# A change to a kernel

A Trainium2 kernel in Tile. Each change is traced through the code before it is run; then its result is given, and at the end why.

## The inputs

From the reference program:

~~~python
D_MODEL = 2048
BATCH = 1
SEQ = 512
DEPTH = 1
N_MIXERS = 4
D_FF = 4 * D_MODEL
NORM_EPS = 1e-6
FNET_GROUPS = 8
FNET_GC = D_MODEL // FNET_GROUPS
CONV_WIDTH = 31
GRID_W = 64
NA_HEADS = 16
NA_HEAD_DIM = D_MODEL // NA_HEADS
NA_WIN_H = 8
NA_WIN_W = 16
NA_QCOLS = 16
NA_KBAND = 2 * NA_WIN_W
S5_GC = 16
S5_GROUPS = D_MODEL // S5_GC
S5_STATE = 64
kernel_name = "hybrid_fnet_conformer_natten_s5_encoder"
~~~

The reference program's inputs, by name, type and shape:

~~~text
x: float32 [1, 512, 2048]
mix_norm: float32 [1, 2048]
fnet_w: float32 [1, 2048, 2048]
fnet_b: float32 [1, 2048]
conv_w_in: float32 [0, 2048, 4096]
conv_b_in: float32 [0, 4096]
conv_w_dw: float32 [0, 31, 2048]
conv_b_dw: float32 [0, 2048]
conv_ln_g: float32 [0, 2048]
conv_ln_b: float32 [0, 2048]
conv_w_out: float32 [0, 2048, 2048]
conv_b_out: float32 [0, 2048]
na_w_qkv: float32 [0, 2048, 6144]
na_q_gain: float32 [0, 128]
na_k_gain: float32 [0, 128]
na_rpb: float32 [0, 16, 15, 31]
na_w_o: float32 [0, 2048, 2048]
s5_w_in: float32 [0, 2048, 2048]
s5_a_re: float32 [0, 2, 128, 64]
s5_a_im: float32 [0, 2, 128, 64]
s5_log_dt: float32 [0, 2, 128]
s5_b_re: float32 [0, 2, 128, 64, 16]
s5_b_im: float32 [0, 2, 128, 64, 16]
s5_c_re: float32 [0, 2, 128, 16, 64]
s5_c_im: float32 [0, 2, 128, 16, 64]
s5_d: float32 [0, 128, 16]
s5_w_glu: float32 [0, 2048, 4096]
mlp_norm: float32 [1, 2048]
mlp_w1: float32 [1, 2048, 8192]
mlp_w2: float32 [1, 8192, 2048]
~~~

## The kernel

This version passes the check below.

~~~python
from contextlib import ExitStack
import numpy as np
import concourse.bass as bass
import concourse.tile as tile
from concourse import mybir
from concourse._compat import with_exitstack
F32 = mybir.dt.float32
F32R = mybir.dt.float32r
AF = mybir.ActivationFunctionType
ALU = mybir.AluOpType
P = 128
S = 512
D = 2048
DFF = 8192
G = 8
GC = D // G
EPS = 1e-6
NP = 258
NQ = 256
NT = P + 2 + P
NF = D // P
NE = 8
ZR = 40
AHEAD = 2
WARM = 10
WL0_AFTER = 11
FOLDS = (4, 5, 6, 7)
LOWS = (9, 9)
START = "zxc"
ADDED = (0, 1, 2)
SUM_AT = 5
HIGH0 = (6, 7)
SPLIT_WX = 11
X_COLS = 3
X_SPLIT = 5
HIGH1 = 2
LOW1 = (3, 3)
RAW_V = (0, 2, 4)
ORDERED = (mybir.EngineType.PE, mybir.EngineType.Activation, mybir.EngineType.DVE, mybir.EngineType.Pool)
NU = 64
BLK = 7 * 256
T1, T3, B11, T4, T2, B21, B22, B12 = range(8)
PRODUCTS = (("P1", 0, 0, B11), ("P2", 0, 1, B21), ("P4", 0, 2, T4), ("P6", 1, 2, T2), ("P7", 1, 0, T3), ("P5", 1, 1, T1), ("P3", 1, 3, B22))
ORTHO = 1.0 / float(np.sqrt(S * GC))
_A = np.arange(128)
_B = np.r_[128, 255:128:-1]
_GROUPS = np.arange(G)[:, None] * GC
_COLS = (_GROUPS[:, :, None] + np.stack([_A, _B])[None]).ravel()
_HALF = np.arange(128)
_FIRST = np.r_[_HALF, 128, 256 - _HALF[1:]]
_ORDER = np.r_[_FIRST, S - _FIRST[1:], 256]
_C1 = [("cc", P + 1), ("ss", P - 1)]
_C2 = [("tab", 4 * NT), ("zq", 1), ("sx", 1)]
_C3 = [("ex", G * P)]
def _offsets(parts):
    off, at = {}, 0
    for name, n in parts:
        off[name] = at
        at += n
    return off, at
def _constants():
    c = np.arange(P)
    odd = (c % 2).astype(np.float64)
    cc = np.cos(2 * np.pi * ((c[:, None] * c[None, :]) % GC) / GC)
    cc[0] = 1 - odd
    cc[:, 0] = 1 - odd
    ss = np.sin(2 * np.pi * ((c[:, None] * c[None, :]) % GC) / GC)
    c1 = [cc, odd[:, None], ss[:, 1:]]
    kp = np.r_[_HALF, 128, 0]
    kq = np.r_[128, _HALF[1:]]
    tabs = []
    for t in range(4):
        n = _ORDER.reshape(2, P, 2)[t // 2, :, t % 2, None]
        tabs += [np.cos(2 * np.pi * ((n * kp) % S) / S) * ORTHO, np.sin(2 * np.pi * ((n * kq) % S) / S) * ORTHO]
    zq = np.ones((P, 1))
    zq[0] = 0.0
    sx = np.where((np.arange(P)[:, None] % 16) < G, 1.0, -1.0)
    c2 = [*tabs, zq, sx]
    ex = np.zeros((P, G, P))
    for g in range(G):
        ex[g, g] = odd
        ex[32 + g, g] = odd
    c3 = [ex.reshape(P, G * P)]
    return [np.concatenate(v, 1).astype(np.float32) for v in ([np.eye(P)], c1, c2, c3)]
@with_exitstack
def fnet_mlp_kernel(ctx: ExitStack, tc, xt, xz, g2t, bt, wl, wx, w1, w2, c0, c1, c2, c3, act_d, out):
    nc = tc.nc
    small = ctx.enter_context(tc.tile_pool(name="small", bufs=1))
    wraw = ctx.enter_context(tc.tile_pool(name="wraw", bufs=2))
    wspl = ctx.enter_context(tc.tile_pool(name="wspl", bufs=2))
    tmp = ctx.enter_context(tc.tile_pool(name="tmp", bufs=1))
    mix = ctx.enter_context(tc.tile_pool(name="mix", bufs=2))
    ps = ctx.enter_context(tc.tile_pool(name="ps", bufs=8, space=bass.MemoryType.PSUM))
    keep = ctx.enter_context(tc.tile_pool(name="keep", bufs=1))
    def f32(t):
        return t.bitcast(F32)
    def bank():
        return ps.tile([P, 512], F32, name="ps")
    def load_w(src):
        raw = wraw.tile([P, D], F32, name="raw", tag="raw")
        nc.sync.dma_start(out=raw, in_=src)
        return raw
    def w_tiles():
        hi = wspl.tile([P, D], F32R, name="w_hi", tag="w_hi")
        lo = wspl.tile([P, D], F32R, name="w_lo", tag="w_lo")
        return hi, lo
    def split_w(raw, hi=None, lo=None):
        if hi is None:
            hi, lo = w_tiles()
        nc.scalar.copy(out=hi, in_=raw)
        nc.vector.tensor_tensor(out=lo, in0=raw, in1=f32(hi), op=ALU.subtract)
        return hi, lo
    def mm3(out_ps, l_hi, l_lo, r_hi, r_lo, start, stop):
        nc.tensor.matmul(out_ps, l_hi, r_hi, start=start, stop=False)
        nc.tensor.matmul(out_ps, l_hi, r_lo, start=False, stop=False)
        nc.tensor.matmul(out_ps, l_lo, r_hi, start=False, stop=stop)
    def rsqrt(v, r, y, t):
        nc.scalar.activation(out=t, in_=v, func=AF.Sqrt)
        nc.vector.reciprocal(out=y, in_=t)
        nc.vector.tensor_tensor(out=t, in0=y, in1=y, op=ALU.mult)
        nc.vector.tensor_tensor(out=t, in0=t, in1=v, op=ALU.mult)
        nc.vector.tensor_scalar(out=t, in0=t, scalar1=-0.5, scalar2=1.5, op0=ALU.mult, op1=ALU.add)
        nc.vector.tensor_tensor(out=r, in0=y, in1=t, op=ALU.mult)
        return r
    def in_program_order(first):
        info = mybir.DependencyInfo(mybir.DependencyClass.NoSync, mybir.DependencyReason.DATA)
        ahead = {}
        for ins in nc.cur_bb.bb.instructions[first:]:
            if ins.engine in ORDERED:
                if ins.engine in ahead:
                    tc.add_manual_dep(ins, ahead[ins.engine], info, reason="program order")
                ahead[ins.engine] = ins.name
    start = len(nc.cur_bb.bb.instructions)
    warm = small.tile([P, 1], F32, name="warm")
    nc.vector.memset(warm, 1.0)
    nc.scalar.activation(out=warm, in_=warm, func=AF.Sqrt)
    all_ones = small.tile([P, P], F32, name="all_ones")
    nc.vector.memset(all_ones, 1.0)
    idle_ps = bank()
    for _ in range(WARM):
        nc.tensor.matmul(idle_ps[:, :P], all_ones, all_ones, start=True, stop=True)
    sums = tmp.tile([P, D], F32, name="sums")
    c0_sb = small.tile([P, P + NF], F32, name="c0_sb")
    g2_sb = small.tile([P, NF], F32, name="g2_sb")
    b_sb = small.tile([P, NF], F32, name="b_sb")
    blk_a = ctx.enter_context(tc.tile_pool(name="blk_a", bufs=3, side="right"))
    def columns(n):
        t = blk_a.tile([P, 3602], F32R, name="cols", tag="blk_a")
        at = 0
        def take(w):
            nonlocal at
            at += w
            return t[:, at - w:at]
        return take
    take = [columns(i) for i in range(3)]
    p_hi = [take[0](NP) for g in range(G)]
    p_lo = [take[1](NP) for g in range(G)]
    qs = [take[g // 5](NQ) for g in range(15)] + [take[2](NQ)]
    q_hi, q_lo = qs[:G], qs[G:]
    xs = take[0](NP)
    wxs = take[2](D)
    ph = tc.alloc_tile_pool(name="ph", bufs=1, side="right")
    ph2 = tc.alloc_tile_pool(name="ph2", bufs=2, side="right")
    o1, n1 = _offsets(_C1)
    o2, n2 = _offsets(_C2)
    o3, n3 = _offsets(_C3)
    ident, g1_sb = c0_sb[:, :P], c0_sb[:, P:]
    c1_sb = ph.tile([P, n1], F32, name="c1_sb")
    c2_sb = ph.tile([P, n2], F32, name="c2_sb")
    ex_r = ph.tile([P, G * P], F32R, name="ex_r")
    x3 = [keep.tile([P, 3, S], F32, name="x3", tag="x3", bufs=5) for _ in range(5)]
    x1 = [x3[f // 3][:, f % 3] for f in range(NF - 1)] + [keep.tile([P, S], F32, name="x15", tag="x15")]
    xz_sb = ph.tile([P, 2 * S + 2], F32, name="xz_sb")
    z8 = ph.tile([P, S], F32R, name="z8")
    wx_raw = ph.tile([P, 256], F32, name="wx_raw")
    wx_hi = ph.tile([P, 256], F32R, name="wx_hi")
    wx_lo = ph.tile([P, 256], F32R, name="wx_lo")
    early_raw = []
    nc.sync.dma_start(out=c0_sb, in_=c0)
    nc.scalar.dma_start(out=x1[1], in_=xt[P:2 * P, :])
    for what in START:
        if what == "x":
            nc.sync.dma_start(out=x1[0], in_=xt[0:P, :])
        elif what == "z":
            nc.scalar.dma_start(out=xz_sb[0:ZR], in_=xz)
        elif what == "c":
            nc.sync.dma_start(out=c1_sb, in_=c1)
    for f in range(2, NF):
        nc.sync.dma_start(out=x1[f], in_=xt[f * P:(f + 1) * P, :])
        if f == WL0_AFTER:
            early_raw.append(load_w(wl[0]))
    nc.vector.memset(f32(ex_r), 0.0)
    nc.vector.memset(f32(z8), 0.0)
    nc.gpsimd.memset(f32(wxs), 0.0)
    nc.gpsimd.dma_start(out=ex_r[0:ZR], in_=c3[0:ZR, o3["ex"]:o3["ex"] + G * P])
    for t in [*p_hi, *p_lo, xs]:
        nc.gpsimd.memset(f32(t)[:, 257:NP], 0.0)
    nc.sync.dma_start(out=c2_sb, in_=c2)
    nc.sync.dma_start(out=wx_raw, in_=wx.rearrange("r (b c) -> (r b) c", b=8))
    early_raw.append(load_w(wl[1]))
    ccx = c1_sb[:, o1["cc"]:o1["cc"] + P + 1]
    ssx = c1_sb[:, o1["ss"]:o1["ss"] + P - 1]
    tab = c2_sb[:, o2["tab"]:o2["tab"] + 4 * NT]
    zq = c2_sb[:, o2["zq"]:o2["zq"] + 1]
    sx = c2_sb[:, o2["sx"]:o2["sx"] + 1]
    def chunk(v, t):
        return v.rearrange("p (h k q) -> p h q k", h=2, q=2)[:, t // 2, t % 2]
    H = D // 2
    raw = ph.tile([P, G, 4, 256], F32, name="raw")
    ms = ph.tile([P, 4, G], F32, name="ms")
    ones = ph.tile([P, 2], F32, name="ones")
    nc.vector.memset(ones, 1.0)
    nc.vector.memset(ms, 0.0)
    quads = [wspl.tile([P, D], F32, name=f"sq{i}", tag=("w_hi", "w_lo")[i]) for i in range(2)]
    added = [quads[i // 4][:, i % 4 * S:(i % 4 + 1) * S] for i in range(8)]
    def add_squares(g):
        if g in ADDED:
            i = 2 * ADDED.index(g)
            for k in (0, 1):
                if i + k:
                    nc.vector.tensor_tensor(out=added[0], in0=added[0], in1=added[i + k], op=ALU.add)
    def square_sums():
        vp = bank()[:, :8]
        for t in range(4):
            nc.tensor.matmul(vp[:, 2 * t:2 * t + 2], chunk(added[0], t), ones, start=True, stop=True)
        nc.vector.tensor_copy(out=ms[:, :, ADDED[0]], in_=vp.rearrange("p (t k) -> p t k", k=2)[:, :, 0])
    def transposes(g):
        if g in ADDED:
            return None
        tp = [bank(), bank()]
        for i in range(2):
            for t in range(4):
                o = (t % 2) * 256 + i * P
                nc.tensor.transpose(out=tp[t // 2][:, o:o + P], in_=chunk(x1[2 * g + i], t), identity=ident)
        return tp
    def squares(g, tp):
        if g in ADDED:
            i = 2 * ADDED.index(g)
            for k in (0, 1):
                nc.scalar.activation(out=added[i + k], in_=x1[2 * g + k], func=AF.Square)
            return
        for t in range(4):
            v = tp[t // 2][:, t % 2 * 256:t % 2 * 256 + 256]
            nc.scalar.activation(out=v, in_=v, func=AF.Square, accum_out=ms[:, t, g:g + 1])
    def fold_channels(g):
        xa, xb = x1[2 * g], x1[2 * g + 1]
        s = ph2.tile([P, S], F32, name="s", tag="s")
        ee = ph2.tile([P, S], F32, name="ee")
        oo = ph2.tile([P, S], F32, name="oo")
        ga = g1_sb[:, 2 * g:2 * g + 1]
        nc.scalar.mul(out=s, in_=xb, mul=g1_sb[:, 2 * g + 1:2 * g + 2])
        nc.vector.scalar_tensor_tensor(out=oo, in0=xa, scalar=ga, in1=s, op0=ALU.mult, op1=ALU.subtract)
        zeros = zero_rows() if g == 0 else iter([])
        next(zeros, None)
        nc.vector.scalar_tensor_tensor(out=ee, in0=xa, scalar=ga, in1=s, op0=ALU.mult, op1=ALU.add)
        next(zeros, None)
        return ee, oo
    def zero_rows():
        z0, z1 = xz_sb[0:ZR, 0:S], xz_sb[0:ZR, S:2 * S]
        nc.scalar.mul(out=z1, in_=z1, mul=xz_sb[0:ZR, 2 * S + 1:2 * S + 2])
        nc.vector.scalar_tensor_tensor(
            out=z0, in0=z0, scalar=xz_sb[0:ZR, 2 * S:2 * S + 1], in1=z1, op0=ALU.mult, op1=ALU.subtract
        )
        yield
        nc.scalar.copy(out=z8[0:ZR], in_=z0)
        nc.vector.tensor_tensor(out=z8[32:ZR], in0=z0[32:ZR], in1=f32(z8)[32:ZR], op=ALU.subtract)
        yield
    def channel_dft(g, ee, oo):
        banks = [bank(), bank()]
        for t in range(4):
            o = (t % 2) * 256 + P + 1
            nc.tensor.matmul(banks[t // 2][:, o:o + P - 1], chunk(oo, t), ssx, start=True, stop=True)
        yield
        for t in range(4):
            o = (t % 2) * 256
            pb = banks[t // 2]
            nc.tensor.matmul(pb[:, o:o + P + 1], chunk(ee, t), ccx, start=True, stop=False)
            nc.tensor.matmul(pb[:, o:o + P], chunk(z8, t), ex_r[:, g * P:(g + 1) * P], start=False, stop=True)
        yield banks
    def keep_raw(g, banks):
        for h in range(2):
            copy = nc.vector.tensor_copy if h == 0 and g in RAW_V else nc.scalar.copy
            copy(out=raw[:, g, 2 * h:2 * h + 2], in_=banks[h].rearrange("p (t k) -> p t k", t=2))
    def split_wx():
        nc.scalar.copy(out=wx_hi, in_=wx_raw)
        nc.vector.tensor_tensor(out=wx_lo, in0=wx_raw, in1=f32(wx_hi), op=ALU.subtract)
        for o, part in ((0, wx_hi), (32, wx_hi), (64, wx_lo)):
            nc.gpsimd.dma_start(out=wxs[o:o + 2 * G].rearrange("r (b c) -> r b c", b=8), in_=part)
    def scale_tables():
        mv = ph.tile([P, 4], F32, name="mv")
        nc.vector.reduce_sum(out=mv, in_=ms, axis=mybir.AxisListType.X)
        nc.vector.tensor_scalar(out=mv, in0=mv, scalar1=1.0 / D, scalar2=EPS, op0=ALU.mult, op1=ALU.add)
        r1 = rsqrt(mv, *(ph.tile([P, 4], F32, name=f"{v}1") for v in ("r", "y", "t")))
        for t in (1, 0, 2, 3):
            ts = tab[:, t * NT:(t + 1) * NT]
            if t % 3:
                nc.vector.tensor_scalar(out=ts, in0=ts, scalar1=r1[:, t:t + 1], scalar2=None, op0=ALU.mult)
            else:
                nc.scalar.mul(out=ts, in_=ts, mul=r1[:, t:t + 1])
    def parity_products(lhs, lo, width):
        bk = bank()
        outs = bk[:, 0:width], bk[:, width:2 * width]
        for odd in (1, 0):
            for t in (odd, 3 - odd):
                nc.tensor.matmul(outs[odd], lhs(t), tab[:, t * NT + lo:t * NT + lo + width], start=t < 2, stop=t >= 2)
        return outs
    def cos_columns(even, odd, tag="ee"):
        full = ph2.tile([P, NP], F32, name="full", tag=tag)
        nc.vector.tensor_tensor(out=full[:, 0:P], in0=even[:, 0:P], in1=odd[:, 0:P], op=ALU.add)
        nc.vector.tensor_tensor(out=full[:, P + 1:256], in0=even[:, 1:P], in1=odd[:, 1:P], op=ALU.subtract)
        nc.vector.tensor_tensor(
            out=full[:, P:257:P], in0=even[:, P:P + 2], in1=odd[:, P:P + 2], op=ALU.subtract
        )
        return full[:, :257]
    def sin_columns(even, odd):
        full = ph2.tile([P, NP], F32, name="full", tag="oo")
        nc.vector.tensor_tensor(out=full[:, 0:P], in0=odd, in1=even, op=ALU.add)
        nc.vector.tensor_tensor(out=full[:, P:256], in0=odd, in1=even, op=ALU.subtract)
        return full[:, :256]
    def odd_columns(odd_ps):
        odd = ph2.tile([P, P + 2], F32, name="odd", tag="odd", bufs=4)[:, :odd_ps.shape[1]]
        nc.scalar.copy(out=odd, in_=odd_ps)
        return odd
    def position_dft(g):
        cp = parity_products(lambda t: raw[:, g, t, 0:P], 0, P + 2)
        sp = parity_products(lambda t: raw[:, g, t, P:], P + 2, P)
        return cp, sp
    def position_columns(cp, sp):
        c_odd, s_odd = odd_columns(cp[1]), odd_columns(sp[1])
        return cos_columns(cp[0], c_odd), sin_columns(sp[0], s_odd)
    def position_split(g, fp, fq):
        nc.scalar.copy(out=p_hi[g][:, :257], in_=fp)
        nc.scalar.mul(out=q_hi[g], in_=fq, mul=zq)
        nc.vector.tensor_tensor(out=p_lo[g][:, :257], in0=fp, in1=f32(p_hi[g])[:, :257], op=ALU.subtract)
        nc.vector.scalar_tensor_tensor(out=q_lo[g], in0=fq, scalar=zq, in1=f32(q_hi[g]), op0=ALU.mult, op1=ALU.subtract)
    def fold_parts(raw_w, n):
        fw = sums[:, n % 2 * H:(n % 2 + 1) * H]
        nc.vector.tensor_tensor(out=fw, in0=raw_w[:, :H], in1=raw_w[:, H:], op=ALU.add)
        yield
        nc.vector.tensor_tensor(out=raw_w[:, :H], in0=raw_w[:, :H], in1=raw_w[:, H:], op=ALU.subtract)
        yield fw, raw_w[:, :H]
    def fold(f):
        if f < NF:
            return list(fold_parts(load_w(wl[f]), f))[1]
        return None
    def split_high(hi, src, parts=(0, 1)):
        w = src[0].shape[1]
        for i in parts:
            nc.scalar.copy(out=hi[:, i * w:(i + 1) * w], in_=src[i])
    def split_low(src, hi, lo, i):
        w = src[0].shape[1]
        cs = slice(i * w, (i + 1) * w)
        nc.vector.tensor_tensor(out=lo[:, cs], in0=src[i], in1=f32(hi[:, cs]), op=ALU.subtract)
    channels = {}
    pending = {}
    folded = {}
    w_split = {}
    folds = [fold_parts(v, n) for n, v in enumerate(early_raw)]
    def fold_step(i):
        v = next(folds[i // 2])
        if i % 2:
            folded[i // 2] = v
    def fillers(g):
        if g == SPLIT_WX:
            split_wx()
        for i in range(4):
            if g == FOLDS[i]:
                fold_step(i)
        if g == HIGH0[0]:
            w_split[0] = w_tiles()
        for i in range(2):
            if g == HIGH0[i]:
                split_high(w_split[0][0], folded[0], (i,))
        for i in range(2):
            if g == LOWS[i]:
                split_low(folded[0], *w_split[0], i)
    channels[0] = fold_channels(0)
    tps = {0: transposes(0)}
    dft0 = channel_dft(0, *channels.pop(0))
    next(dft0)
    tps[1] = transposes(1)
    for g in range(G):
        if g and g + 1 < G:
            tps[g + 1] = transposes(g + 1)
        if g + 1 < G:
            channels[g + 1] = fold_channels(g + 1)
        squares(g, tps.pop(g))
        if g == G - 1:
            scale_tables()
        if g >= AHEAD:
            keep_raw(g - AHEAD, pending.pop(g - AHEAD))
        add_squares(g)
        if g == SUM_AT and ADDED:
            square_sums()
        *_, pending[g] = dft0 if g == 0 else channel_dft(g, *channels.pop(g))
        fillers(g)
    fillers(8)
    for g in sorted(pending)[:-1]:
        keep_raw(g, pending.pop(g))
    fillers(9)
    banks_f = (bank(), bank())
    def linear_p(f, gs, mp):
        hi, lo = w_split[f]
        for g in gs:
            cs = slice(g * P, (g + 1) * P)
            mm3(mp[:, :NP], hi[:, cs], lo[:, cs], p_hi[g], p_lo[g], g == 0, False)
    def linear_x(f, mp):
        nc.tensor.matmul(mp[:, :NP], wxs[:, f * P:(f + 1) * P], xs, start=False, stop=True)
    def linear_q(f, gs, mq):
        hi, lo = w_split[f]
        for g in gs:
            cs = slice(H + g * P, H + (g + 1) * P)
            mm3(mq[:, :NQ], hi[:, cs], lo[:, cs], q_hi[g], q_lo[g], g == 0, g == G - 1)
    mp, mq = banks_f
    xcol = ph.tile([P, 4, 16, G], F32, name="xcol")
    src = raw[:, :, :, P].rearrange("p g t -> p t g").unsqueeze(2)
    pend = {g: position_dft(g) for g in range(2)}
    cols = {}
    for g in range(G + 1):
        if g < G:
            cols[g] = position_columns(*pend.pop(g))
        if g == 0:
            keep_raw(G - 1, pending.pop(G - 1))
            nc.vector.tensor_copy(out=xcol, in_=src.broadcast_to([P, 4, 16, G]))
        fillers(g + 10)
        if g == HIGH1:
            w_split[1] = w_tiles()
            split_high(w_split[1][0], folded[1], (0,))
        if g == HIGH1 + 1:
            split_high(w_split[1][0], folded[1], (1,))
        for i in range(2):
            if g == LOW1[i]:
                split_low(folded[1], *w_split[1], i)
        if g:
            position_split(g - 1, *cols.pop(g - 1))
        if g == X_COLS:
            full = cos_columns(even, odd_columns(odd), "s")
        if g == X_SPLIT:
            nc.scalar.mul(out=xs[:, :257], in_=full, mul=sx)
            nc.vector.scalar_tensor_tensor(
                out=xs[32:64, :257], in0=full[32:64], scalar=sx[32:64], in1=f32(xs)[32:64, :257], op0=ALU.mult, op1=ALU.subtract
            )
        if g + 2 < G:
            pend[g + 2] = position_dft(g + 2)
        if g == 0:
            even, odd = parity_products(lambda t: xcol[:, t].rearrange("p a b -> p (a b)"), 0, P + 2)
        if g:
            linear_p(0, [g - 1], mp)
            linear_q(0, [g - 1], mq)
        if g == G:
            linear_x(0, mp)
    nc.sync.dma_start(out=g2_sb, in_=g2t)
    nc.sync.dma_start(out=b_sb, in_=bt)
    ph2.release()
    ph.release()
    blk_b = ctx.enter_context(tc.tile_pool(name="blk_b", bufs=5, side="right"))
    def block(i):
        return (blk_a if i % 8 < 3 else blk_b).tile(
            [P, 2 * BLK], F32R, name="blk", tag="blk_a" if i % 8 < 3 else "blk_b"
        )
    total = bank()
    pairs = [None] * 8
    sq = [None] * NF
    def square(f):
        if f % 4 == 0:
            tile4 = mix.tile([P, 4, S], F32, name="sq", tag="mix")
            sq[f:f + 4] = [tile4[:, i] for i in range(4)]
        nc.scalar.activation(out=sq[f], in_=x1[f], func=AF.Square)
    def add_square(f):
        for t in range(4):
            nc.tensor.matmul(
                total[:, 2 * t:2 * t + 2], sq[f][:, t * P:(t + 1) * P], all_ones[:, :2],
                start=f == 0 and t == 0, stop=f == NF - 1 and t == 3, skip_group_check=True,
            )
    def split_pos(f):
        if f % 2 == 0:
            pairs[f // 2] = block(f // 2 + 3)
        o = (B21 if f % 2 else B11) * 256
        hi, lo = (pairs[f // 2][:, k * BLK + o:k * BLK + o + S] for k in range(2))
        nc.scalar.mul(out=hi, in_=x1[f], mul=g2_sb[:, f:f + 1])
        yield
        nc.vector.scalar_tensor_tensor(out=lo, in0=x1[f], scalar=g2_sb[:, f:f + 1], in1=f32(hi), op0=ALU.mult, op1=ALU.subtract)
        yield
    def sub(out, a, b):
        return nc.vector.tensor_tensor(out=out, in0=a, in1=b, op=ALU.subtract)
    def add(out, a, b):
        return nc.vector.tensor_tensor(out=out, in0=a, in1=b, op=ALU.add)
    def combined(t):
        return t[:, :6].rearrange("p (a b) k -> p a (b k)", a=2)[:, :, :S]
    def make_pair(i):
        t = mix.tile([P, 8, 256], F32, name="halves", tag="mix")
        for f in (2 * i, 2 * i + 1):
            to = t[:, B21:B22 + 1] if f % 2 else t[:, B11:B12 + 1:B12 - B11]
            nc.scalar.mul(out=to, in_=x1[f].rearrange("p (t k) -> p t k", t=2), mul=g2_sb[:, f:f + 1])
        sub(t[:, T1:T3 + 1], t[:, B12].unsqueeze(1).broadcast_to([P, 2, 256]), t[:, B11:B22 + 1:B22 - B11])
        sub(t[:, T2], t[:, B11], t[:, T3])
        sub(t[:, T4], t[:, B21], t[:, T2])
        hi, lo = (combined(pairs[i][:, k * BLK:(k + 1) * BLK].rearrange("p (s k) -> p s k", k=256)) for k in range(2))
        yield
        nc.scalar.copy(out=hi, in_=combined(t))
        yield
        sub(lo, combined(t), f32(hi))
        yield
    def evacuate(f, mp, mq):
        bf = b_sb[:, f:f + 1]
        xx = x1[f]
        both = bass.AP(tensor=mp.tensor, offset=mp.offset, ap=[mp.ap[0], (1, 2), (1, 256)])
        xv = xx.rearrange("p (t k) -> p t k", t=2)
        yield nc.vector.scalar_tensor_tensor(out=xv, in0=both, scalar=bf, in1=xv, op0=ALU.add, op1=ALU.add)
        yield nc.vector.tensor_tensor(out=xx[:, 1:256], in0=xx[:, 1:256], in1=mq[:, 1:256], op=ALU.subtract)
        yield nc.vector.tensor_tensor(out=xx[:, 256:511], in0=xx[:, 256:511], in1=mq[:, 1:256], op=ALU.add)
    raws = {}
    quads_of = {}
    def load_unit(n):
        if n < NU:
            raws[n] = load_w(w1[n])
    def prepare(n):
        if n >= NU:
            return
        if n < 4:
            quads_of[n] = split_w(raws.pop(n))
            return
        r = raws.pop(n).rearrange("p (s k) -> p s k", s=4)
        c = sums.rearrange("p (s k) -> p s k", s=4)
        hi = [keep.tile([P, 3, S], F32R, name="a_hi", tag="x3", bufs=5), wspl.tile([P, 4, S], F32R, name="b_hi", tag="w_hi")]
        lo = [keep.tile([P, 3, S], F32R, name="a_lo", tag="x3", bufs=5), wspl.tile([P, 4, S], F32R, name="b_lo", tag="w_lo")]
        nc.scalar.copy(out=hi[0], in_=r[:, :3])
        sub(c[:, 0], r[:, 3], r[:, 0])
        add(c[:, 2], c[:, 0], r[:, 2])
        add(c[:, 1], r[:, 3], r[:, 2])
        sub(c[:, 3], r[:, 1], c[:, 2])
        yield
        nc.scalar.copy(out=hi[1], in_=c)
        sub(lo[0], r[:, :3], f32(hi[0]))
        sub(lo[1], c, f32(hi[1]))
        quads_of[n] = hi, lo
        yield
    def multiply_plain(n, banks):
        hi, lo = quads_of.pop(n)
        for i, parts in enumerate(((0, 1), (3, 2))):
            for v in range(2):
                if n == 0:
                    banks[i, v] = bank()
                for k in range(2):
                    for j, part in enumerate(parts):
                        o = part * S + (2 * k + v) * P
                        b = pairs[2 * n + k]
                        at = (B21 if j else B11) * 256
                        mm3(
                            banks[i, v], hi[:, o:o + P], lo[:, o:o + P], b[:, at:at + S], b[:, BLK + at:BLK + at + S],
                            n == 0 and k == 0 and j == 0, n == 3 and k == 1 and j == 1,
                        )
    def multiply(n, banks):
        hi, lo = quads_of.pop(n)
        u = n % 4
        for name, part, slot, mov in PRODUCTS:
            if u == 0:
                banks[name] = bank()
            for v in range(2):
                out_ps = banks[name][:, v * 256:(v + 1) * 256]
                for k in range(2):
                    cs = slice((2 * k + v) * P, (2 * k + v + 1) * P)
                    w_hi, w_lo = hi[part][:, slot, cs], lo[part][:, slot, cs]
                    b = pairs[2 * u + k]
                    m_hi, m_lo = b[:, mov * 256:(mov + 1) * 256], b[:, BLK + mov * 256:BLK + (mov + 1) * 256]
                    first, end = u == 0 and k == 0, u == 3 and k == 1
                    for i, (w, m) in enumerate(((w_hi, m_hi), (w_hi, m_lo), (w_lo, m_hi))):
                        nc.tensor.matmul(
                            out_ps, w, m, start=first and v == 0 and i == 0, stop=end and v == 1 and i == 2, skip_group_check=True
                        )
    def first_copy(banks, act):
        nc.scalar.copy(out=act[:, 0], in_=banks["P1"])
    def gather(banks, act):
        c11, c21, c22, c12 = (act[:, i] for i in range(4))
        add(c12, banks["P6"], c11)
        add(c11, banks["P2"], c11)
        add(c22, banks["P7"], c12)
        add(c21, banks["P4"], c22)
        add(c12, banks["P5"], c12)
        add(c22, banks["P5"], c22)
        add(c12, banks["P3"], c12)
    def gather_plain(banks, act, r2):
        for i in range(2):
            for v in range(2):
                o = v * 256
                to = act[:, 1:3, o:o + 256] if i else act[:, 0:4:3, o:o + 256]
                two = [t.rearrange("p (t k) -> p t k", t=2) for t in (banks[i, v], r2)]
                nc.vector.scalar_tensor_tensor(out=to, in0=two[0], scalar=0.0, in1=two[1], op0=ALU.max, op1=ALU.mult)
    def activate(p, act, r2):
        for h in range(2 if p else 0):
            v = act[:, 2 * h:2 * h + 2].rearrange("p s (t k) -> p (s t) k", t=2)
            rr = r2[:, h * 256:(h + 1) * 256].unsqueeze(1).broadcast_to([P, 4, 256])
            nc.vector.scalar_tensor_tensor(out=v, in0=v, scalar=0.0, in1=rr, op0=ALU.max, op1=ALU.mult)
        nc.scalar.activation(out=act, in_=act, func=AF.Square)
        nc.scalar.dma_start(out=act_d[p].rearrange("p (s k) -> p s k", s=4), in_=act)
    folded[2] = fold(2)
    for f in range(NF):
        if f:
            mp, mq = bank(), bank()
            gs = range(G)
            linear_p(f, gs, mp)
            linear_x(f, mp)
            linear_q(f, gs, mq)
        if f > 1:
            add_square(f - 2)
        n = f + 2
        if n < NF:
            w_split[n] = w_tiles()
            split_high(w_split[n][0], folded[n])
        if f == NF - 1:
            list(prepare(0))
        ev = evacuate(f, mp, mq)
        for i in range(2):
            next(ev)
            if n < NF:
                split_low(folded[n], *w_split[n], i)
        for _ in ev:
            pass
        pos = split_pos(f) if f < 10 else iter([])
        next(pos, None)
        square(f)
        nc.sync.dma_start(out=out[f * P:(f + 1) * P, :], in_=x1[f])
        if f + 3 < NF:
            folded[f + 3] = fold(f + 3)
        next(pos, None)
        if f == NF - 3:
            load_unit(0)
            load_unit(1)
    add_square(NF - 2)
    add_square(NF - 1)
    load_unit(2)
    def norm_scale():
        v, r, y, t = (small.tile([P, 4], F32, name=f"n{i}") for i in range(4))
        nc.vector.tensor_scalar(
            out=v, in0=total[:, 0:8:2], scalar1=1.0 / D, scalar2=EPS, op0=ALU.mult, op1=ALU.add
        )
        rsqrt(v, r, y, t)
        wide = sums[:, :S]
        nc.scalar.copy(out=wide.rearrange("p (t k) -> p t k", t=4), in_=r.unsqueeze(2).broadcast_to([P, 4, P]))
        yield
        across = bank()
        for i in range(4):
            cs = slice(i * P, (i + 1) * P)
            nc.tensor.matmul(across[:, cs], wide[:, cs], ident, start=True, stop=True)
        r2 = keep.tile([P, S], F32, name="r2")
        nc.scalar.copy(out=r2, in_=across)
        yield r2
    loaded = {}
    ready = {}
    def load_act(p, t=None):
        if p < 16:
            loaded[p] = mix.tile([P, 4, S], F32, name="a_raw", tag="mix") if t is None else t
            nc.scalar.dma_start(out=loaded[p], in_=act_d[p].rearrange("p (s k) -> p s k", s=4))
    def split_act(p):
        if p >= 16:
            return
        src = loaded.pop(p)
        hi, lo = (block(2 * p + k + 3)[:, :4 * S].rearrange("p (s k) -> p s k", s=4) for k in range(2))
        nc.scalar.copy(out=hi, in_=src)
        sub(lo, src, f32(hi))
        ready[p] = hi, lo
    def positions(t, k):
        v = k % 2 * 256
        return t[:, 0:4:3, v:v + 256] if k < 2 else t[:, 1:3, v:v + 256]
    split2 = {}
    NG = 64
    def load2(m):
        if m < NG:
            raws[m] = load_w(w2[m])
    def prepare2(m):
        if m < NG:
            split2[m] = split_w(raws.pop(m))
    banks, act = {}, None
    done = None
    norm = norm_scale()
    for n in range(NU):
        p, u = divmod(n, 4)
        if n:
            load_unit(n + 2)
        if n == NU - 2:
            load2(0)
        if n == NU - 1:
            load2(1)
            load_act(0, mix.tile([P, 4, S], F32, name="a_raw", tag="mix"))
            load_act(1, sums.rearrange("p (s k) -> p s k", s=4))
        unit = prepare(n + 1)
        next(unit, None)
        if p:
            multiply(n, banks)
        else:
            multiply_plain(n, banks)
        if p and u == 3:
            act = mix.tile([P, 4, S], F32, name="act", tag="mix")
            first_copy(banks, act)
        next(unit, None)
        if n < 2:
            for f in ((10, 11), (12, 13, 14, 15))[n]:
                list(split_pos(f))
        if n == 0:
            next(norm)
        if n == 1:
            r2 = next(norm)
        if not p:
            for _ in zip(make_pair(2 * n), make_pair(2 * n + 1)):
                pass
        if n == NU - 1:
            prepare2(0)
            split_act(0)
            split_act(1)
        if u == 0 and done:
            activate(*done, r2)
            done = None
        if u == 3:
            if p:
                gather(banks, act)
            else:
                act = mix.tile([P, 4, S], F32, name="act", tag="mix")
                gather_plain(banks, act, r2)
            done = p, act
    activate(*done, r2)
    for m in range(NG):
        e, dp = divmod(m, 8)
        load2(m + 2)
        if dp in (0, 2):
            load_act(2 * e + 2 + dp // 2)
        prepare2(m + 1)
        if dp in (4, 6):
            split_act(2 * e + 2 + dp // 2 - 2)
        hi, lo = split2.pop(m)
        yp = [bank(), bank()]
        last = m == NG - 1
        order = [(k, u) for u in range(2) for k in range(8)] if last else [(k, u) for k in range(8) for u in range(2)]
        for k, u in order:
            cs = slice(k * 256 + u * P, k * 256 + (u + 1) * P)
            a_hi, a_lo = (positions(t, k % 4) for t in ready[2 * e + k // 4])
            mm3(yp[u], hi[:, cs], lo[:, cs], a_hi, a_lo, k == 0, k == 7)
        ys = keep.tile([P, 3, S], F32, name="ys", tag="x3", bufs=5)
        for u in range(2):
            nc.scalar.copy(out=ys[:, u], in_=yp[u])
            if last:
                nc.gpsimd.dma_start(out=out[(2 * dp + u) * P:(2 * dp + u + 1) * P, :], in_=ys[:, u], accum_op=ALU.add)
        if not last:
            to = out[2 * dp * P:(2 * dp + 2) * P, :].rearrange("(u p) s -> p u s", p=P)
            nc.gpsimd.dma_start(out=to, in_=ys[:, :2], accum_op=ALU.add)
    in_program_order(start)
def _quads(w):
    q = w.reshape(4, 2, 2, P, 16, 2, 2, P).transpose(4, 0, 3, 5, 2, 1, 6, 7)
    q = np.stack([q[:, :, :, 0, 0], q[:, :, :, 0, 1], q[:, :, :, 1, 1], q[:, :, :, 1, 0]], 3)
    return q.reshape(NU, P, D)
def kernel(**inputs):
    import concourse.bacc as bacc
    from concourse.bass_utils import run_bass_kernel_spmd
    x = np.asarray(inputs["x"])[0]
    wf = np.asarray(inputs["fnet_w"])[0][:, _COLS]
    w1 = np.asarray(inputs["mlp_w1"])[0][_COLS]
    w2 = np.asarray(inputs["mlp_w2"])[0][:, _COLS]
    g1 = np.asarray(inputs["mix_norm"])[0]
    xt = x.T[:, _ORDER]
    wf4 = wf.reshape(G, GC, NF, P)
    c0, c1, c2, c3 = _constants()
    xz = np.zeros((ZR, 2 * S + 2), x.dtype)
    for o in (0, 32):
        xz[o:o + G] = np.concatenate([xt[0::GC], xt[128::GC], g1[0::GC, None], g1[128::GC, None]], 1)
    arrays = {
        "xt": xt[_COLS],
        "xz": xz,
        "g2t": np.asarray(inputs["mlp_norm"])[0][_COLS].reshape(NF, P).T,
        "bt": np.asarray(inputs["fnet_b"])[0][_COLS].reshape(NF, P).T,
        "wl": np.stack([wf4[:, _A], wf4[:, _B]]).transpose(3, 2, 0, 1, 4).reshape(NF, P, D),
        "wx": np.concatenate([wf[0::GC], wf[128::GC]]),
        "w1": _quads(w1),
        "w2": w2.reshape(NE, 8, P, 8, 256).transpose(0, 3, 2, 1, 4).reshape(NE * 8, P, D),
        "c0": np.concatenate([c0, g1[_COLS].reshape(NF, P).T], 1),
        "c1": c1,
        "c2": c2,
        "c3": c3,
    }
    arrays = {f"in_{k}": np.ascontiguousarray(v) for k, v in arrays.items()}
    nc = bacc.Bacc("TRN2", target_bir_lowering=False, num_devices=1, dynamic_dma_scratch_size=4096)
    args = [
        nc.dram_tensor(k, v.shape, mybir.dt.from_np(v.dtype), kind="ExternalInput").ap()
        for k, v in arrays.items()
    ]
    args.append(nc.dram_tensor("act_d", (16, P, D), F32).ap())
    args.append(nc.dram_tensor("out_0", (D, S), F32, kind="ExternalOutput").ap())
    with tile.TileContext(nc) as tc:
        fnet_mlp_kernel(tc, *args)
    res = run_bass_kernel_spmd(nc, [arrays], core_ids=[0]).results[0]["out_0"]
    full = np.empty((S, D), np.float32)
    full[np.ix_(_ORDER, _COLS)] = res.T
    return full[None]
~~~

## The check

Each version is built for the chip and then run in the instruction-level simulator with its race detector on. The run must end, and the outputs must be finite and agree with the reference within bounds. A version can fail by a data race, a semaphore race, a deadlock, NaN or inf, wrong values, a read of memory that it has not written, or a refusal by the build. The simulator fills memory that was never written with NaN and refuses most reads of bytes that still belong to an earlier tile. Tile gives a tile its slot at its first write; tiles of one tag take their slots in the order in which the code first writes them, while other ready work may be reordered; a deadlock over slots is found when the kernel is built.

## Change 1, to the kernel above

~~~diff
--- before.py
+++ after.py
@@ -19,7 +19,6 @@
 NQ = 256
 NT = P + 2 + P
 NF = D // P
-NE = 8
 ZR = 40
 AHEAD = 2
 WARM = 10
@@ -38,9 +37,16 @@
 RAW_V = (0, 2, 4)
 ORDERED = (mybir.EngineType.PE, mybir.EngineType.Activation, mybir.EngineType.DVE, mybir.EngineType.Pool)
 NU = 64
+RUNS = [(1, 0, 1), (2, 0, 2), (3, 0, 3)] + [(p, 4 * j + p, 4) for j in range(3) for p in range(4)]
+RUNS += [(0, 12, 4), (1, 13, 3), (2, 14, 2), (3, 15, 1)]
+UNITS2 = [(i, p, q, q == at, q == at + n - 1) for i, (p, at, n) in enumerate(RUNS) for q in range(at, at + n)]
 BLK = 7 * 256
 T1, T3, B11, T4, T2, B21, B22, B12 = range(8)
+U1, U3, U2, U4, A11, A21, A22, A12 = range(8)
+PRODUCTS2 = (("P1", 0, 0, A11), ("P2", 0, 1, A21), ("P4", 0, 2, U4), ("P6", 1, 2, U2), ("P7", 1, 0, U3), ("P5", 1, 1, U1), ("P3", 1, 3, A22))
 PRODUCTS = (("P1", 0, 0, B11), ("P2", 0, 1, B21), ("P4", 0, 2, T4), ("P6", 1, 2, T2), ("P7", 1, 0, T3), ("P5", 1, 1, T1), ("P3", 1, 3, B22))
+ROW_AT = [61, 62, 63, 64, 66, 67, 69, 70] + [NU + 4 * (q - 4) + 8 + 2 * k for q in range(4, 16) for k in range(2)]
+ASIDE_AT = (NU + 46, NU + 50, NU + 54, NU + 57)
 ORTHO = 1.0 / float(np.sqrt(S * GC))
 _A = np.arange(128)
 _B = np.r_[128, 255:128:-1]
@@ -83,7 +89,7 @@
     c3 = [ex.reshape(P, G * P)]
     return [np.concatenate(v, 1).astype(np.float32) for v in ([np.eye(P)], c1, c2, c3)]
 @with_exitstack
-def fnet_mlp_kernel(ctx: ExitStack, tc, xt, xz, g2t, bt, wl, wx, w1, w2, c0, c1, c2, c3, act_d, out):
+def fnet_mlp_kernel(ctx: ExitStack, tc, xt, xz, g2t, bt, wl, wx, w1, w2, c0, c1, c2, c3, act_d, acc_d, out):
     nc = tc.nc
     small = ctx.enter_context(tc.tile_pool(name="small", bufs=1))
     wraw = ctx.enter_context(tc.tile_pool(name="wraw", bufs=2))
@@ -512,10 +518,10 @@
     raws = {}
     quads_of = {}
     def load_unit(n):
-        if n < NU:
-            raws[n] = load_w(w1[n])
+        if n < 2 * NU:
+            raws[n] = load_w(w1[n] if n < NU else w2[n - NU])
     def prepare(n):
-        if n >= NU:
+        if n >= 2 * NU:
             return
         if n < 4:
             quads_of[n] = split_w(raws.pop(n))
@@ -550,23 +556,21 @@
                             banks[i, v], hi[:, o:o + P], lo[:, o:o + P], b[:, at:at + S], b[:, BLK + at:BLK + at + S],
                             n == 0 and k == 0 and j == 0, n == 3 and k == 1 and j == 1,
                         )
-    def multiply(n, banks):
+    def multiply(n, banks, blocks, products, opening, closing):
         hi, lo = quads_of.pop(n)
-        u = n % 4
-        for name, part, slot, mov in PRODUCTS:
-            if u == 0:
+        for name, part, slot, mov in products:
+            if opening:
                 banks[name] = bank()
             for v in range(2):
                 out_ps = banks[name][:, v * 256:(v + 1) * 256]
-                for k in range(2):
+                for k, b in enumerate(blocks):
                     cs = slice((2 * k + v) * P, (2 * k + v + 1) * P)
                     w_hi, w_lo = hi[part][:, slot, cs], lo[part][:, slot, cs]
-                    b = pairs[2 * u + k]
                     m_hi, m_lo = b[:, mov * 256:(mov + 1) * 256], b[:, BLK + mov * 256:BLK + (mov + 1) * 256]
-                    first, end = u == 0 and k == 0, u == 3 and k == 1
+                    first, end = opening and v == 0 and k == 0, closing and v == 1 and k == 1
                     for i, (w, m) in enumerate(((w_hi, m_hi), (w_hi, m_lo), (w_lo, m_hi))):
                         nc.tensor.matmul(
-                            out_ps, w, m, start=first and v == 0 and i == 0, stop=end and v == 1 and i == 2, skip_group_check=True
+                            out_ps, w, m, start=first and i == 0, stop=end and i == 2, skip_group_check=True
                         )
     def first_copy(banks, act):
         nc.scalar.copy(out=act[:, 0], in_=banks["P1"])
@@ -592,7 +596,9 @@
             rr = r2[:, h * 256:(h + 1) * 256].unsqueeze(1).broadcast_to([P, 4, 256])
             nc.vector.scalar_tensor_tensor(out=v, in0=v, scalar=0.0, in1=rr, op0=ALU.max, op1=ALU.mult)
         nc.scalar.activation(out=act, in_=act, func=AF.Square)
-        nc.scalar.dma_start(out=act_d[p].rearrange("p (s k) -> p s k", s=4), in_=act)
+        for v in range(2):
+            to = act_d[2 * p + v].rearrange("q (s k) -> q s k", s=4)
+            nc.scalar.dma_start(out=to, in_=act[:, :, v * 256:(v + 1) * 256])
     folded[2] = fold(2)
     for f in range(NF):
         if f:
@@ -619,7 +625,9 @@
         pos = split_pos(f) if f < 10 else iter([])
         next(pos, None)
         square(f)
-        nc.sync.dma_start(out=out[f * P:(f + 1) * P, :], in_=x1[f])
+        p, h, v = f // 4, f % 4 // 2, f % 2
+        to = out[p].rearrange("q (s v k) -> q s v k", s=4, v=2)[:, :, v]
+        nc.sync.dma_start(out=to[:, 1:3] if h else to[:, 0:4:3], in_=x1[f].rearrange("q (t k) -> q t k", t=2))
         if f + 3 < NF:
             folded[f + 3] = fold(f + 3)
         next(pos, None)
@@ -645,54 +653,87 @@
         r2 = keep.tile([P, S], F32, name="r2")
         nc.scalar.copy(out=r2, in_=across)
         yield r2
-    loaded = {}
-    ready = {}
-    def load_act(p, t=None):
-        if p < 16:
-            loaded[p] = mix.tile([P, 4, S], F32, name="a_raw", tag="mix") if t is None else t
-            nc.scalar.dma_start(out=loaded[p], in_=act_d[p].rearrange("p (s k) -> p s k", s=4))
-    def split_act(p):
-        if p >= 16:
-            return
-        src = loaded.pop(p)
-        hi, lo = (block(2 * p + k + 3)[:, :4 * S].rearrange("p (s k) -> p s k", s=4) for k in range(2))
+    rows = {}
+    mixed = [None] * 32
+    def load_row(k):
+        rows[k] = mix.tile([P, 8, 256], F32, name="row", tag="mix")
+        nc.sync.dma_start(out=rows[k][:, A11:], in_=act_d[k].rearrange("q (s k) -> q s k", s=4))
+    def make_row(k):
+        t = rows.pop(k)
+        sub(t[:, U1:U3 + 1], t[:, A12].unsqueeze(1).broadcast_to([P, 2, 256]), t[:, A11:A22 + 1:2])
+        sub(t[:, U2], t[:, A11], t[:, U3])
+        sub(t[:, U4], t[:, A21], t[:, U2])
+        yield
+        mixed[k] = block(k + 11)
+        hi, lo = (mixed[k][:, i * BLK:(i + 1) * BLK] for i in range(2))
+        src = t[:, :A12].rearrange("p s k -> p (s k)")
         nc.scalar.copy(out=hi, in_=src)
+        yield
         sub(lo, src, f32(hi))
-        ready[p] = hi, lo
-    def positions(t, k):
-        v = k % 2 * 256
-        return t[:, 0:4:3, v:v + 256] if k < 2 else t[:, 1:3, v:v + 256]
-    split2 = {}
-    NG = 64
-    def load2(m):
-        if m < NG:
-            raws[m] = load_w(w2[m])
-    def prepare2(m):
-        if m < NG:
-            split2[m] = split_w(raws.pop(m))
+        yield
+    KEPT = (("P1", "P4", "P7", "P6"), ("P2", "P5", "P3"))
+    def parts_of(p):
+        yield acc_d[p][:, :4 * S]
+        yield acc_d[p][:, 4 * S:]
+    def put_aside(p, banks, anew):
+        tiles = [mix.tile([P, 4, S], F32, name="aside", tag="mix") for _ in KEPT]
+        for name, *_ in PRODUCTS2:
+            for t, names in zip(tiles, KEPT):
+                if name in names:
+                    nc.scalar.copy(out=t[:, names.index(name)], in_=banks[name])
+        for t, names, to in zip(tiles, KEPT, parts_of(p)):
+            src = t[:, :len(names)].rearrange("p s k -> p (s k)")
+            if anew:
+                nc.gpsimd.dma_start(out=to, in_=src)
+            else:
+                nc.gpsimd.dma_start(out=to, in_=src, accum_op=ALU.add)
+    def load_aside(p):
+        tiles = [mix.tile([P, 4, S], F32, name="aside", tag="mix") for _ in KEPT]
+        for t, names, src in zip(tiles, KEPT, parts_of(p)):
+            nc.sync.dma_start(out=t[:, :len(names)].rearrange("p s k -> p (s k)"), in_=src)
+        return tiles
+    def add_out(p, t):
+        nc.gpsimd.dma_start(out=out[p], in_=t.rearrange("p s k -> p (s k)"), accum_op=ALU.add)
+    def gather_aside(p, tiles):
+        (c11, c21, c22, c12), (b2, b5, b3) = ([t[:, i] for i in range(len(names))] for t, names in zip(tiles, KEPT))
+        add(c12, c12, c11)
+        add(c11, c11, b2)
+        add(c22, c22, c12)
+        add(c21, c21, c22)
+        add(c12, c12, b5)
+        add(c22, c22, b5)
+        add(c12, c12, b3)
+        add_out(p, tiles[0])
     banks, act = {}, None
     done = None
     norm = norm_scale()
-    for n in range(NU):
+    loads = {ROW_AT[k] - 1: k for k in range(32)}
+    makes = {ROW_AT[k]: k for k in range(32)}
+    asides = {}
+    for n in range(2 * NU):
         p, u = divmod(n, 4)
         if n:
             load_unit(n + 2)
-        if n == NU - 2:
-            load2(0)
-        if n == NU - 1:
-            load2(1)
-            load_act(0, mix.tile([P, 4, S], F32, name="a_raw", tag="mix"))
-            load_act(1, sums.rearrange("p (s k) -> p s k", s=4))
+        if n in loads:
+            load_row(loads[n])
         unit = prepare(n + 1)
         next(unit, None)
-        if p:
-            multiply(n, banks)
+        if n >= NU:
+            i, p, q, opening, closing = UNITS2[n - NU]
+            final = i >= len(RUNS) - 4
+            multiply(n, banks, mixed[2 * q:2 * q + 2], PRODUCTS2, opening, closing)
         else:
-            multiply_plain(n, banks)
-        if p and u == 3:
+            opening, closing, final = u == 0, u == 3, p > 0
+            if p:
+                multiply(n, banks, pairs[2 * u:2 * u + 2], PRODUCTS, opening, closing)
+            else:
+                multiply_plain(n, banks)
+        if closing and final:
             act = mix.tile([P, 4, S], F32, name="act", tag="mix")
             first_copy(banks, act)
         next(unit, None)
+        row = make_row(makes[n]) if n in makes else iter([])
+        next(row, None)
         if n < 2:
             for f in ((10, 11), (12, 13, 14, 15))[n]:
                 list(split_pos(f))
@@ -700,53 +741,44 @@
             next(norm)
         if n == 1:
             r2 = next(norm)
-        if not p:
+        if n < 4:
             for _ in zip(make_pair(2 * n), make_pair(2 * n + 1)):
                 pass
-        if n == NU - 1:
-            prepare2(0)
-            split_act(0)
-            split_act(1)
-        if u == 0 and done:
+        if n <= NU and u == 0 and done:
             activate(*done, r2)
             done = None
-        if u == 3:
+        list(row)
+        if closing and n < NU:
             if p:
                 gather(banks, act)
             else:
                 act = mix.tile([P, 4, S], F32, name="act", tag="mix")
                 gather_plain(banks, act, r2)
             done = p, act
-    activate(*done, r2)
-    for m in range(NG):
-        e, dp = divmod(m, 8)
-        load2(m + 2)
-        if dp in (0, 2):
-            load_act(2 * e + 2 + dp // 2)
-        prepare2(m + 1)
-        if dp in (4, 6):
-            split_act(2 * e + 2 + dp // 2 - 2)
-        hi, lo = split2.pop(m)
-        yp = [bank(), bank()]
-        last = m == NG - 1
-        order = [(k, u) for u in range(2) for k in range(8)] if last else [(k, u) for k in range(8) for u in range(2)]
-        for k, u in order:
-            cs = slice(k * 256 + u * P, k * 256 + (u + 1) * P)
-            a_hi, a_lo = (positions(t, k % 4) for t in ready[2 * e + k // 4])
-            mm3(yp[u], hi[:, cs], lo[:, cs], a_hi, a_lo, k == 0, k == 7)
-        ys = keep.tile([P, 3, S], F32, name="ys", tag="x3", bufs=5)
-        for u in range(2):
-            nc.scalar.copy(out=ys[:, u], in_=yp[u])
-            if last:
-                nc.gpsimd.dma_start(out=out[(2 * dp + u) * P:(2 * dp + u + 1) * P, :], in_=ys[:, u], accum_op=ALU.add)
-        if not last:
-            to = out[2 * dp * P:(2 * dp + 2) * P, :].rearrange("(u p) s -> p u s", p=P)
-            nc.gpsimd.dma_start(out=to, in_=ys[:, :2], accum_op=ALU.add)
+        elif closing and final:
+            gather(banks, act)
+            add_out(p, act)
+        elif closing:
+            put_aside(p, banks, i < 4)
+        if n in ASIDE_AT:
+            asides[n] = load_aside(ASIDE_AT.index(n))
+        if n - 1 in asides:
+            gather_aside(ASIDE_AT.index(n - 1), asides.pop(n - 1))
     in_program_order(start)
 def _quads(w):
     q = w.reshape(4, 2, 2, P, 16, 2, 2, P).transpose(4, 0, 3, 5, 2, 1, 6, 7)
     q = np.stack([q[:, :, :, 0, 0], q[:, :, :, 0, 1], q[:, :, :, 1, 1], q[:, :, :, 1, 0]], 3)
     return q.reshape(NU, P, D)
+def _quads2(w):
+    q = w.reshape(16, 2, 2, P, 4, 2, 2, P).transpose(0, 4, 3, 5, 1, 2, 6, 7)
+    q = np.stack([q[:, :, :, 0, 0], q[:, :, :, 0, 1], q[:, :, :, 1, 1], q[:, :, :, 1, 0]], 3)
+    return q.reshape(16, 4, P, D)[[u[2] for u in UNITS2], [u[1] for u in UNITS2]]
+def assemble(res):
+    c = res.reshape(4, P, 4, 2, 256)
+    full = np.empty((S, D), np.float32)
+    rows = np.stack([np.stack([c[:, :, 0], c[:, :, 3]], 3), np.stack([c[:, :, 1], c[:, :, 2]], 3)], 1)
+    full[np.ix_(_ORDER, _COLS)] = rows.transpose(0, 1, 3, 2, 4, 5).reshape(D, S).T
+    return full
 def kernel(**inputs):
     import concourse.bacc as bacc
     from concourse.bass_utils import run_bass_kernel_spmd
@@ -769,7 +801,7 @@
         "wl": np.stack([wf4[:, _A], wf4[:, _B]]).transpose(3, 2, 0, 1, 4).reshape(NF, P, D),
         "wx": np.concatenate([wf[0::GC], wf[128::GC]]),
         "w1": _quads(w1),
-        "w2": w2.reshape(NE, 8, P, 8, 256).transpose(0, 3, 2, 1, 4).reshape(NE * 8, P, D),
+        "w2": _quads2(w2),
         "c0": np.concatenate([c0, g1[_COLS].reshape(NF, P).T], 1),
         "c1": c1,
         "c2": c2,
@@ -781,11 +813,10 @@
         nc.dram_tensor(k, v.shape, mybir.dt.from_np(v.dtype), kind="ExternalInput").ap()
         for k, v in arrays.items()
     ]
-    args.append(nc.dram_tensor("act_d", (16, P, D), F32).ap())
-    args.append(nc.dram_tensor("out_0", (D, S), F32, kind="ExternalOutput").ap())
+    args.append(nc.dram_tensor("act_d", (32, P, D // 2), F32).ap())
+    args.append(nc.dram_tensor("acc_d", (4, P, 7 * S), F32).ap())
+    args.append(nc.dram_tensor("out_0", (4, P, D), F32, kind="ExternalOutput").ap())
     with tile.TileContext(nc) as tc:
         fnet_mlp_kernel(tc, *args)
     res = run_bass_kernel_spmd(nc, [arrays], core_ids=[0]).results[0]["out_0"]
-    full = np.empty((S, D), np.float32)
-    full[np.ix_(_ORDER, _COLS)] = res.T
-    return full[None]
+    return assemble(res)[None]
~~~

### Trace

1. Hunks in order.
   - Constants: `NE` goes. `RUNS`, `UNITS2`, the U/A slot names, `PRODUCTS2`, `ROW_AT` and `ASIDE_AT` come.
   - The signature gains `acc_d`. `act_d` becomes (32, P, 1024) and `out` becomes (4, P, 2048).
   - `load_unit` and `prepare` run to 128 units. They touch tags `raw`, `x3`, `w_hi`, `w_lo` and the tile `sums`.
   - `multiply` takes blocks, products, opening and closing. It touches seven PSUM banks.
   - `activate` stores two halves. The x1 store to `out` gets a new layout.
   - `load_act`, `split_act`, `positions` and the w2 loop go. `load_row`, `make_row`, `put_aside`, `load_aside`, `gather_aside` and `add_out` come, all on tag `mix`, with `mixed` on `blk_a`/`blk_b`.
   - The main loop runs 128 trips. `_quads2` and `assemble` are host code.

2. Does `UNITS2` cover each (p, q) once? The first three runs give 1+2+3 = 6, twelve runs of 4 give 48, and the tail gives 4+3+2+1 = 10, so 64. For p=1: q 0, then 1-4, 5-8, 9-12, then 13-15. For p=3: 0-2, 3-6, 7-10, 11-14, 15. There are 19 runs. `final = i >= len(RUNS) - 4` picks i = 15..18, and `i < 4` picks the first run of p = 1, 2, 3, 0. Coverage is right.

3. Are rows made before use? Unit 64 reads `mixed[0:2]`, made at 61 and 62. Unit 66 reads q=1, made at 63 and 64. Unit 69 reads q=2 (66, 67). Unit 73 reads q=3 (69, 70). Unit 77 reads q=4 (72, 74). Unit 121 reads q=15 (116, 118). Every read follows its maker.

4. Are the block slots free? `block(k + 11)` with k=0 gives 11 % 8 = 3, the `blk_b` slot of `pairs[0]`, last read at n=60; it is made at 61, after that multiply. `mixed[8]` at 72 replaces `mixed[0]`, last read at n=70. q=5 at 76 replaces q=1, last read at 74. q=15 at 116 replaces q=11, last read at 114. This rotation closes.

5. Is the algebra preserved? `t[:, A11:A22+1:2]` is slots 4 and 6, so U1 = A12-A11 and U3 = A12-A22. U2 = A11-U3 and U4 = A21-U2 match the T forms. `:A12` is 7·256 = `BLK`. In `_quads2`, dff splits as (q, half, k, P), which matches `act_d[2 * p + v]` holding both halves for one v; the transpose puts h_out and h_in at axes 3 and 4, as the stack expects. `gather_aside` forms c12 = P6+P1, c11 = P1+P2, c22 = P7+c12, c21 = P4+c22, the same as `gather`. Values agree.

6. Are the new transfers shaped and placed legally? The x1 store has [P, 2, 256] on both sides. `acc_d[p]` splits into 2048 and 1536 columns, matching 4·512 and 3·512. The accumulating DMAs are issued from gpsimd, and the Trainium skill's DMA page ties accumulation to that path. No DMA touches PSUM: the banks go through `nc.scalar.copy` first. The `mix` slot is still 8 KiB, since `row` is 8·256·4 bytes like `halves`.

7. Does tag `mix`, with `bufs=2`, have a slot for each first write? Trace from n=59.
   - n=59: act(14) gets a slot at `first_copy`.
   - n=60: `load_row(0)` takes the other slot; `activate` then reads act(14) for the last time and stores it.
   - n=61: `load_row(1)` takes act(14)'s slot after that store. `make_row(0)` frees row 0.
   - n=62: `load_row(2)` takes row 0's slot. `make_row(1)` frees row 1.
   - n=63: `load_row(3)` takes row 1's slot. Rows 2 and 3 now hold both slots.
   Still in n=63, u=3 and p=15, so `closing and final` is true: `act = mix.tile(...)`, then `first_copy(banks, act)`, a ScalarE copy that is act(15)'s first write. It needs a third slot.

8. Can anything free one before `first_copy`? Row 2 is freed only after `make_row(2)`, whose reads include `nc.scalar.copy(out=hi, in_=src)` and `sub(lo, src, f32(hi))`. In n=63 the text calls `first_copy` first; `row = make_row(makes[n])` comes after `next(unit, None)`, and its copy comes in `list(row)`. Row 3 is made at n=64, later still.

9. Could the scheduler move the row's copy ahead of `first_copy`? `in_program_order(start)` chains every Activation instruction to the preceding one, since `ORDERED` contains `mybir.EngineType.Activation`. So the row copy depends on `first_copy`. Could act(15) take its slot before row 3? Tiles of one tag are first written in code order, and `load_row(3)` is traced at the top of n=63. Neither escape exists. The cycle is: `first_copy` → slot of row 2 → row 2's ScalarE copy → program order → `first_copy`.

10. Is there a second place? At n=66, `load_row(5)` holds one slot until 67. `put_aside(2, ...)` at the end of n=66 writes P1 into its first tile and then P2 into its second. The second needs either row 5's slot, freed by ScalarE work in n=67, or the first tile's slot, freed only after its P4, P6 and P7 copies. All of those are later in the ScalarE chain. This is the same kind of cycle, independent of the first.

11. PSUM during `put_aside`: seven product banks are read by ScalarE, and the next opening run takes banks as each copy ends. `PRODUCTS2` order matches the copy order, with one bank of the eight spare, so this rotates without a cycle.

12. Ranking: the slot cycle at n=63 holds on every schedule the program-order chain allows, and n=66 would repeat it. Arithmetic, layouts and row timing look sound. The forecast is that the build finds a deadlock over the `mix` slots before anything is simulated.

Verdict before the run: it deadlocks (chance of passing: 4 in 100).

### Result

The version deadlocked.

~~~text
DeadlockException: Deadlock detected!
Tile act_8371 (needed by I-8372, InstTensorCopy from kernel.py::576) is waiting for a slot of tag 'mix' of pool 'mix' (bufs=2); all of that tag's slots are held by row_8170, row_8276.
Tile ps_8413 (needed by I-8414, InstMatmult from kernel.py::572) is waiting for a slot of tag 'ps' (without tag= or offset=, a tile's tag is its name) of pool 'ps' (bufs=8); all of that tag's slots are held by ps_7963, ps_7976, ps_7989, ps_8002, ps_8015, ps_8028, ps_8041, ps_8400.
Tile raw_8516 (needed by I-8517, InstDMACopy from kernel.py::107) is waiting for a slot of tag 'raw' (without tag= or offset=, a tile's tag is its name) of pool 'wraw' (bufs=2); all of that tag's slots are held by raw_8274, raw_8389.
If the tiles on a line above must be live at the same time, raise bufs= for their tag or give some of them another tag.
  line 819, in kernel: with tile.TileContext(nc) as tc:
~~~

## Trying a fix

Steps 7 to 9 found it: act_8371, needed by I-8372 in `first_copy`, waits at n=63 behind row_8170 and row_8276, rows 2 and 3. Step 10's cycle recurs at n=69 and n=73, 77 onward. `ROW_AT` must keep rows clear of every closing.

~~~diff
--- before.py
+++ after.py
@@ -46,5 +46,5 @@
 PRODUCTS2 = (("P1", 0, 0, A11), ("P2", 0, 1, A21), ("P4", 0, 2, U4), ("P6", 1, 2, U2), ("P7", 1, 0, U3), ("P5", 1, 1, U1), ("P3", 1, 3, A22))
 PRODUCTS = (("P1", 0, 0, B11), ("P2", 0, 1, B21), ("P4", 0, 2, T4), ("P6", 1, 2, T2), ("P7", 1, 0, T3), ("P5", 1, 1, T1), ("P3", 1, 3, B22))
-ROW_AT = [61, 62, 63, 64, 66, 67, 69, 70] + [NU + 4 * (q - 4) + 8 + 2 * k for q in range(4, 16) for k in range(2)]
+ROW_AT = [60, 61, 62, 63, 66, 68, 69, 71] + [NU + 4 * (q - 4) + 8 + k for q in range(4, 16) for k in range(2)]
 ASIDE_AT = (NU + 46, NU + 50, NU + 54, NU + 57)
 ORTHO = 1.0 / float(np.sqrt(S * GC))
~~~

Only row 3 now coexists with the last `act`, and no row loaded by a `put_aside` is still unmade after it: makes at 65, 67, 70, 74 are gone. Blocks stay free: row 0 follows the multiply of n=60, row 5 precedes 69, row 7 precedes 73, and later pairs fall inside their windows. The four `load_aside` calls also fit two slots. No space is added. The remaining risk is an unseen fault in the new DRAM accumulation or layout. Chance of passing: 84 in 100.

The patched version passed the check.

The pass confirms that the new `ROW_AT` leaves no slot cycle and keeps values right; it was not run on a chip. The patch cures the fault: it makes rows 0 to 3 one trip earlier and rows 5 and 7 one trip later, and gives up the two-trip spacing of the rows from 8 on. "clear of every closing" overstates: row 0 is held at the closing of n=59 and row 3 at that of n=63, which two slots allow. "makes at 65" were never there: the failing list has 64, then 66. The moves at n=66, 69, 73 and later were not run singly.

## Why change 1 failed

The deciding rule, from the stated check, is that tiles of one tag are first written in code order; the NoSync chain in the code fixes the order on each of the four engines in `ORDERED`. A first write must therefore not precede, on its own engine, the work that frees its slot. Before the change, `load_act(0, ...)` was the only other `mix` tile at n=63, since `load_act(1, ...)` used `sums`, so `act` still had a slot.

On a chip. The build stops while the instructions are being ordered, so no program exists and nothing reaches a chip.

The trace in hindsight. Steps 7 to 9 decided it, and the message names those holders. Recounted: 19 runs, 64 units, row 2 made at 63, row 3 at 64, row 5 loaded at 66. Step 10's second cycle stands on the code, since the build never reported it alone. The patched version avoids it: row 5 is made at 68, so it is loaded at 67, after the aside tiles of n=66. The passing run also bears out the algebra and the bank order of steps 5 and 11, whose lines are shared. For the failing schedule the block rotation of step 4 rests on the code. Step 6 is too wide where it sends all banks through `nc.scalar.copy`: in the final runs `gather` reads six of them on VectorE into `act`. Its conclusion holds, since the DMA reads only `act`.

To carry over. When prefetched tiles join a tag with few slots and engines are held to program order, list the tag's live tiles at every first write. Check that at least one slot can be freed without work that must follow that write, on its own engine or through another.
